# Hybrid trunk: S5, gated linear attention, Mamba, layer norm, squared-ReLU feed-forward

A Trainium2 kernel in Tile, and a series of changes to it. Each change is traced through the code, then its result is given.

The kernel runs 1024 tokens and 16 meta tokens through three mixers, an output projection, layer norm and a 4096-wide feed-forward with squared ReLU. In the projections and the feed-forward, TensorE works on operands split into a high and a low part, so that each product is three matmuls (mm3); later feed-forward pieces use a seven-product scheme (strassen_units) with intermediate sums kept in DRAM tiles. The attention and Mamba mixers go through the sequence in chunks of 128 tokens, with per-chunk buffers in hb and MS and running states in St and S2. Most weights arrive in "raw" tiles and are split into "hi" and "lo" tiles taken from a rotating list of pools. The framework places the semaphores from the tile accesses it traces, and a tile's slot passes on after the last access to that tile.

## The inputs

The reference program's inputs, by name, type and shape:

~~~text
x: float32 [1, 1024, 1024]
meta_tokens: float32 [16, 1024]
w_in: float32 [1, 1024, 3078]
hgrn_lb_logits: float32 [1, 384]
hgrn_norm_w: float32 [1, 64]
m2_conv_w: float32 [1, 4, 896]
m2_conv_b: float32 [1, 896]
m2_dt_bias: float32 [1, 6]
m2_a_log: float32 [1, 6]
m2_d: float32 [1, 6]
m2_norm_w: float32 [1, 384]
s5_a_re: float32 [1, 16, 64]
s5_a_im: float32 [1, 16, 64]
s5_log_dt: float32 [1, 16]
s5_b_re: float32 [1, 16, 64, 16]
s5_b_im: float32 [1, 16, 64, 16]
s5_c_re: float32 [1, 16, 16, 64]
s5_c_im: float32 [1, 16, 16, 64]
s5_d: float32 [1, 256]
s5_glu_w: float32 [1, 256, 256]
s5_glu_b: float32 [1, 256]
w_out: float32 [1, 1024, 1024]
ln1_g: float32 [1, 1024]
ln1_b: float32 [1, 1024]
w_mlp_in: float32 [1, 1024, 4096]
w_mlp_out: float32 [1, 4096, 1024]
ln2_g: float32 [1, 1024]
ln2_b: float32 [1, 1024]
~~~

## The kernel

This version passes the check below. Parts that the changes do not touch are left out, as marked.

~~~python
from contextlib import ExitStack
import concourse.bass as bass
import concourse.tile as tile
from concourse import mybir
from concourse._compat import with_exitstack
F32 = mybir.dt.float32
F32R = mybir.dt.float32r
I32 = mybir.dt.int32
AF = mybir.ActivationFunctionType
ALU = mybir.AluOpType
AX = mybir.AxisListType
PSUM = bass.MemoryType.PSUM
DRAM = bass.MemoryType.DRAM
D = 1024
SEQ = 1024
META = 16
NPRE = 4
T = SEQ + META
KD = D // 128
DFF = 4096
ALPHA = 2.0 ** 0.25
LN_EPS = 1e-5
RMS_EPS = 1e-6
S5_MAX_RE = -1e-4
NCH = SEQ // 128
SL = 8
SJ = T // SL
MAGIC = 1.5 * 2.0 ** 23
TWO_PI = 6.283185307179586
GELU_C = 0.7978845608028654
_PACK = [("convw", 28), ("convb", 7), ("lbl", 3), ("hnw", 1), ("s5d", 2), ("glub", 2),
         ("are", 8), ("aim", 8), ("ldt", 8), ("bre", 128), ("bim", 128), ("cre", 128), ("cim", 128),
         ("dtb", 6), ("alog", 6), ("md", 6), ("mnw", 384)]
POFF = {}
# ... lines 35 to 38 left out
NPACK = _o
HALF = SEQ // 2
# ... lines 41 to 54 left out
def tile_trunk(ctx, tc, xT, x_tok, w_vdt, w_ch, w_out, w_mi, w_mo, glu_w, pack, kconst,
               ln_gb, out, dbg=None):
    nc = tc.nc
    V, S, G, PE = nc.vector, nc.scalar, nc.gpsimd, nc.tensor
    dbg = dbg or {}
    def dump(name, ap):
        if name in dbg:
            nc.sync.dma_start(out=dbg[name], in_=ap)
    def tt(e, out, a, b, op):
        e.tensor_tensor(out=out, in0=a, in1=b, op=op)
    def mul(e, out, a, b):
        e.tensor_tensor(out=out, in0=a, in1=b, op=ALU.mult)
    def add(e, out, a, b):
        e.tensor_tensor(out=out, in0=a, in1=b, op=ALU.add)
    def sub(e, out, a, b):
        e.tensor_tensor(out=out, in0=a, in1=b, op=ALU.subtract)
    def stt(out, a, s, b, op0, op1):
        V.scalar_tensor_tensor(out=out, in0=a, scalar=s, in1=b, op0=op0, op1=op1)
    def ts(e, out, a, s1, s2=None, op0=ALU.mult, op1=None):
        if s2 is None:
            e.tensor_scalar(out=out, in0=a, scalar1=s1, scalar2=None, op0=op0)
        else:
            e.tensor_scalar(out=out, in0=a, scalar1=s1, scalar2=s2, op0=op0, op1=op1)
    def split(hi, lo, src, e=V):
        S.copy(hi, src)
        sub(e, lo, src, hi.bitcast(F32))
    def scale(out, src, col):
        S.activation(out=out, in_=src, func=AF.Identity, scale=col)
    def mm3(out, wh, wl, xh, xl, start, stop, **kw):
        PE.matmul(out, wh, xh, start=start, stop=False, **kw)
        PE.matmul(out, wh, xl, start=False, stop=False, **kw)
        PE.matmul(out, wl, xh, start=False, stop=stop, **kw)
    const = ctx.enter_context(tc.tile_pool(name="const", bufs=1))
    small = ctx.enter_context(tc.tile_pool(name="small", bufs=2))
    dram = ctx.enter_context(tc.tile_pool(name="dram", bufs=1, space=DRAM))
    sgp = ctx.enter_context(tc.tile_pool(name="sig", bufs=3, side="right"))
    cmx = ExitStack()
    cm = cmx.enter_context(tc.tile_pool(name="cm", bufs=1, side="right"))
    pk = cm.tile([128, NPACK], F32, name="pk")
    ident = const.tile([128, 128], F32, name="ident")
    kc = cm.tile([128, 706], F32, name="kc")
# ... lines 96 to 107 left out
    def rsqrt(out, x, n):
        i = small.tile([128, 8], F32, tag="rs_i", name="rs_i")
        h = small.tile([128, 8], F32, tag="rs_h", name="rs_h")
        t = small.tile([128, 8], F32, tag="rs_t", name="rs_t")
# ... lines 112 to 122 left out
    eps = const.tile([128, 2], F32, name="eps")
    V.memset(eps[:, 0:1], LN_EPS)
    V.memset(eps[:, 1:2], RMS_EPS)
    def rsqrt_log(out, x, n, scale, e):
        h = small.tile([128, 8], F32, tag="rs_h", name="rs_h")
        t = small.tile([128, 8], F32, tag="rs_t", name="rs_t")
        y = small.tile([128, 8], F32, tag="rs_i", name="rs_y")
# ... lines 130 to 140 left out
    rings = [lambda: wpool.tile([128, 512], F32, tag="raw", name="raw")]
    def load_raw(src):
        rings.append(rings.pop(0))
        raw = rings[-1]()
        nc.sync.dma_start(out=raw, in_=src)
        return raw
    def load_h(src, dst=None):
        return split_w(load_raw(src), dst)
    def split_w(raw, dst=None):
        if dst is None:
            slots.append(slots.pop(0))
            pool = slots[-1]
            hi = pool.tile([128, 512], F32R, tag="hi", name="hi")
            lo = pool.tile([128, 512], F32R, tag="lo", name="lo")
# ... lines 155 to 157 left out
        return hi, lo
    def load_w(src):
        return [load_h(src[:, 512 * j:512 * j + 512]) for j in range(2)]
    def kslices(w):
        return [[p.rearrange("p (k m) -> p k m", k=4)[:, k] for p in h] for h in w for k in range(4)]
    wpool = ctx.enter_context(tc.tile_pool(name="w", bufs=4))
    slots += [wpool] * 4
    def stage():
        return sgp.tile([128, 512], F32, tag="sig", name="sig")
# ... lines 167 to 169 left out
    for nm, n in (("x1", HALF), ("x0", H0)):
        xpool = xs_ctx.enter_context(tc.tile_pool(name=nm, bufs=1))
        xs.insert(0, [xpool.tile([128, KD, n], F32R, name=nm + p) for p in "hl"])
    def xcols(k, c0, n):
        half, o = (0, 0) if c0 < H0 else (1, H0)
        return [p[:, k, c0 - o:c0 - o + n] for p in xs[half]]
    hg = ExitStack()
    hpool = hg.enter_context(tc.tile_pool(name="hg", bufs=1, side="right", reuse_waits="tile"))
    NH = NCH // 2
    vt = [hpool.tile([128, 384], F32, name=f"v{t}") for t in range(NH + 1)]
    v_d = dram.tile([NH, 128, 384], F32, name="v_d")
    zf_d = dram.tile([128, 3, HALF], F32, name="zf_d")
    kf_d = dram.tile([128, 3, HALF], F32, name="kf_d")
    qr_d = dram.tile([128, 3, HALF], F32, name="qr_d")
    mb_small = cm.tile([128, 9, 6], F32, name="dtraw")
    G.memset(mb_small, 0.0)
    def tok(t):
        return (0, META) if t == 0 else (META + 128 * (t - 1), 128)
    stgx = ExitStack()
    stg = stgx.enter_context(tc.tile_pool(name="stg", bufs=1))
    s5 = ExitStack()
    spool = s5.enter_context(tc.tile_pool(name="s5", bufs=1))
    st0 = ExitStack()
    wv = st0.enter_context(tc.tile_pool(name="wv", bufs=1, side="right"))
    wvh = wv.tile([128, KD, 390], F32R, name="wvh")
    wvl = wv.tile([128, KD, 390], F32R, name="wvl")
    ps0 = st0.enter_context(tc.tile_pool(name="ps0", bufs=8, space=PSUM))
    pv = {t: ps0.tile([128, 512], F32, tag="pv", name="pv") for t in range(1, 9)}
    for k in range(KD):
        wr = wv.tile([128, 390], F32, tag="wvr", name="wvr", bufs=2)
        nc.sync.dma_start(out=wr, in_=w_vdt[:, k, :])
        xr = wv.tile([128, T], F32, tag="xr", name="xr", bufs=2)
# ... lines 202 to 222 left out
    p0 = ps0.tile([128, 512], F32, tag="pv", name="pv")
# ... lines 224 to 228 left out
    zq = hg.enter_context(tc.tile_pool(name="zq", bufs=1, side="right", reuse_waits="tile"))
    zf = zq.tile([128, 3, META + HALF], F32, name="zf")
    kf = zq.tile([128, 3, META + HALF], F32, name="kf")
    qr = zq.tile([128, 3, HALF], F32, name="qr")
    psM = ctx.enter_context(tc.tile_pool(name="psM", bufs=1, space=PSUM, reuse_waits="tile"))
    psG = ctx.enter_context(tc.tile_pool(name="psG", bufs=3, space=PSUM, reuse_waits="tile"))
    def pg():
        return psG.tile([128, 512], F32, tag="g", name="pg")
    def pm(tag, bufs):
        return psM.tile([128, 512], F32, tag=tag, name="pm_" + tag, bufs=bufs)
    def p_sc():
        return pm("sc", 2)
    def p_tr():
        return pm("tr", 1)
    def p_o():
        return pm("o", 2)
# ... lines 245 to 251 left out
    u_d = dram.tile([2, 128, SL, SJ], F32, name="u_d")
    y_d = dram.tile([2, 128, SL, SJ], F32, name="y_d")
    mixA_d = dram.tile([128, 3, SEQ], F32, name="mixA_d")
    mixC_d = dram.tile([128, 2, SEQ], F32, name="mixC_d")
    def exp_small(out, x):
        k = spool.tile([128, 8], F32, name="ex_k", tag="ex_k")
        r = spool.tile([128, 8], F32, name="ex_r", tag="ex_r")
# ... lines 259 to 270 left out
    def s5_params():
        n8 = lambda nm: spool.tile([128, 8], F32, name=nm)
# ... lines 273 to 328 left out
    def bc(a, shape, axes):
        for ax in axes:
            a = a.unsqueeze(ax)
        return a.to_broadcast(shape)
    S5T = {}
    def s5_small():
        cs, sn, mag, lr, li, sre, sim = s5_params()
        tmp = [spool.tile([128, 128], F32, name=f"cts{i}") for i in range(2)]
        sh = [128, 8, 16]
        bbr = spool.tile(sh, F32, name="bbr")
        bbi = spool.tile(sh, F32, name="bbi")
        cmul(V, bbr, bbi, bc(sre, sh, [2]), bc(sim, sh, [2]), pc("bre", 8), pc("bim", 8), [8, 16], tmp)
        pwr = spool.tile([128, 8, 9], F32, name="pwr")
        pwi = spool.tile([128, 8, 9], F32, name="pwi")
# ... lines 343 to 351 left out
        e8 = [spool.tile([128, 8, 1], F32, name=f"e8{i}") for i in range(6)]
# ... lines 353 to 357 left out
        rho = spool.tile([128, 8], F32, name="rho")
# ... lines 359 to 361 left out
        ncr = spool.tile([128, 8, 16], F32, name="ncr")
        ts(V, ncr, pc("cre", 8), -1.0)
        S5T.update(bbr=bbr, bbi=bbi, pwr=pwr, pwi=pwi, e8=a, rho=rho, ncr=ncr)
    def s5_tables(ct):
        i4 = slice(4 * ct, 4 * ct + 4)
        tg = [spool.tile([128, 576], F32, tag=f"ctg{i}", name=f"ctg{i}") for i in range(2)]
        er = spool.tile([128, 4, SJ + 1], F32, tag="er", name="er")
        ei = spool.tile([128, 4, SJ + 1], F32, tag="ei", name="ei")
# ... lines 370 to 382 left out
        wt = spool.tile([128, 2, 4, 8, 16], F32, tag="bufA", name="wt")
# ... lines 384 to 386 left out
        cpr = spool.tile(sh5, F32, tag="cpr", name="cpr")
        cpn = spool.tile(sh5, F32, tag="cpn", name="cpn")
# ... lines 389 to 392 left out
    def s5_weights(ct, K):
        wt, cpr, cpn = K["wt"], K["cpr"], K["cpn"]
        W = spool.tile([128, 4, 2, 128], F32, tag="W5", name="W5")
# ... lines 396 to 402 left out
        Tz = spool.tile([128, 8, 128], F32, tag="Tz", name="Tz")
        for g2 in range(2):
            KS = spool.tile([16, 4, 240], F32, tag="bufC", name="KS")
# ... lines 406 to 418 left out
    def s5_in(ct):
        U = sp2.tile([128, 8, SJ], F32, tag="U5", name="U5")
# ... lines 421 to 424 left out
    def s5_half(ct, K, U):
        W, er, ei = K["W"], K["er"], K["ei"]
        ta = spool.tile([128, 2, 4, SJ], F32, tag="bufA", name="ta5")
        tb = spool.tile([128, 2, 4, SJ], F32, tag="bufC", name="tb5")
# ... lines 429 to 446 left out
        X = ta
        V.memset(X[:, :, :, 0:1], 0.0)
        n = SJ - 1
        tg = [spool.tile([128, 576], F32, tag=f"ctg{i}", name=f"ctg{i}") for i in range(2)]
        cmul(V, X[:, 0, :, 1:SJ], X[:, 1, :, 1:SJ], z[:, 0, :, 0:n], z[:, 1, :, 0:n],
             er[:, :, 1:SJ], ei[:, :, 1:SJ], [4, n], tg)
        Y = spool.tile([128, 8, SJ], F32, tag="bufC", name="Y5")
# ... lines 454 to 466 left out
        y = sp2.tile([128, T], F32, name=f"g2{ct}")
        p = sp2.tile([128, T], F32, tag="uch", name="gp")
# ... lines 469 to 478 left out
    def s5_glu(g2):
        gw = sp2.tile([128, 2, 256], F32, name="gw")
        nc.sync.dma_start(out=gw, in_=glu_w)
        for co in range(2):
            mc = spool.tile([128, SEQ], F32, tag="bufC", name="mc")
            for tb in range(2):
# ... lines 485 to 490 left out
                sg = sp2.tile([128, 512], F32, tag="glus", name="glus")
# ... lines 492 to 495 left out
            dump(f"mixC{co}", mc)
    def ev_to(dst):
        def f(ps, c0, n):
            S.copy(dst[:, c0:c0 + n], ps)
        return f
    lb = cm.tile([128, 3], F32, name="lb")
    oml = cm.tile([128, 3], F32, name="oml")
    def hg_bounds():
        lbl = pc("lbl")
        mx = cm.tile([128, 3], F32, name="lbmx")
        ex = cm.tile([128, 3], F32, name="lbex")
        rc = cm.tile([128, 3], F32, name="lbrc")
# ... lines 508 to 515 left out
        def f(ps, c0, n):
            near = c0 < META + HALF
            a = zf[:, ct, c0:c0 + n] if near else stage()
            k = kf[:, ct, c0:c0 + n] if near else stage()
            S.activation(out=a, in_=ps, func=AF.Sigmoid)
            S.activation(out=k, in_=ps, func=AF.Sigmoid, scale=-1.0)
            S.activation(out=a, in_=a, func=AF.Identity, scale=oml[:, ct:ct + 1], bias=lb[:, ct:ct + 1])
            if not near:
                nc.sync.dma_start(out=zf_d[:, ct], in_=a)
                nc.sync.dma_start(out=kf_d[:, ct], in_=k)
        return f
    def ev_q(ct):
        def f(ps, c0, n):
            sg = stage()
            S.activation(out=sg, in_=ps, func=AF.Sigmoid)
            if c0 < META + HALF:
                mul(V, qr[:, ct], sg, ps)
            else:
                mul(V, sg, sg, ps)
                nc.sync.dma_start(out=qr_d[:, ct], in_=sg)
        return f
    def ev_u(uch):
        def f(ps, c0, n):
            j0, nj = c0 // SL, n // SL
            S.copy(uch[:, :, j0:j0 + nj], ps.rearrange("p (j s) -> p s j", s=SL))
        return f
    xb_d = dram.tile([128, 7, T], F32, name="xb_d")
    convw, convb = pc("convw", 7), pc("convb")
    def proj_xbc(ct):
        raw = stg.tile([128, T + 3], F32, tag="craw", name="craw", bufs=2)
        V.memset(raw[:, 0:3], 0.0)
        gemm_ch(14 + ct, TB3, ev_to(raw[:, 3:T + 3]))
        cv = stg.tile([128, T], F32, tag="cv", name="cv", bufs=2)
# ... lines 549 to 555 left out
    sp2 = s5.enter_context(tc.tile_pool(name="s5b", bufs=1, reuse_waits="tile"))
    hg_bounds()
    def proj_u(ct):
        uch = sp2.tile([128, SL, SJ], F32, tag="uch", name="uch")
        gemm_ch(ct, TB3, ev_u(uch))
        nc.sync.dma_start(out=u_d[ct], in_=uch)
    proj_u(0)
    U = s5_in(0)
# ... lines 564 to 570 left out
    U = s5_in(1)
# ... lines 572 to 583 left out
    mb = mbx.enter_context(tc.tile_pool(name="mb", bufs=1, side="right", reuse_waits="tile"))
    St = cm.tile([128, 3, 64], F32, name="St")
    HB = []
    hwp = [None]
    def hg_buffers(n):
        wk = ExitStack()
        hw = wk.enter_context(tc.tile_pool(name=f"hw{n}", bufs=1, side="right", reuse_waits="tile"))
        hwp[0] = hw
        HB.clear()
        for i in range(n):
            hb = dict(A=hw.tile([128, 3, 2, 128], F32, name=f"A{i}"), B=hw.tile([128, 3, 128], F32, name=f"B{i}"),
                      QK=hw.tile([128, 3, 128], F32, name=f"QK{i}"), P=hw.tile([128, 6, 64], F32, name=f"P{i}"),
                      v0=hw.tile([128, 384], F32, name=f"v0_{i}"), Py=hw.tile([128, 6, 64], F32, name=f"Py{i}"),
                      F={h: hw.tile([128, 3, 128 // h], F32, name=f"F{h}_{i}") for h in (2, 4, 8, 16, 32, 64, 128)})
# ... lines 598 to 600 left out
            G.memset(hb["v0"][64:128], 0.0)
            HB.append(hb)
        return wk
    def hw_tile(shape, tag, bufs=1):
        return hwp[0].tile(shape, F32, tag=tag, name=tag, bufs=bufs)
    hms = slice(0, 64), slice(64, 128)
    km2 = cm.tile([128, 5, 32], I32, name="km2")
    for x in range(2):
        G.tensor_copy(km2[hms[x]], km.rearrange("p (a b) -> p a b", a=5)[hms[x], :, 32 * x:32 * x + 32])
    def hg_gates(hb, c0, n):
        hb["F"][1] = zf[:, :, c0:c0 + n]
        for ct in range(3):
            scale(hb["B"][:, ct, :n], kf[:, ct, c0:c0 + n], oml[:, ct:ct + 1])
    def hg_decay(hb, h, n, with_a):
        nb = n // (2 * h)
        F = hb["F"][h][:, :, :n // h].rearrange("p c (b two) -> p c b two", two=2)
        Bv = hb["B"][:, :, :n].rearrange("p c (b two l) -> p c b two l", two=2, l=h)
        if with_a:
            for hh in range(2):
                Av = hb["A"][hms[hh], :, hh, :n].rearrange("p c (b two l) -> p c b two l", two=2, l=h)[:, :, :, 1, :]
                mul(V, Av, Av, F[hms[hh], :, :, 0:1].to_broadcast([64, 3, nb, h]))
        mul(V, Bv[:, :, :, 0, :], Bv[:, :, :, 0, :], F[:, :, :, 1:2].to_broadcast([128, 3, nb, h]))
        mul(V, hb["F"][2 * h][:, :, :nb], F[:, :, :, 0], F[:, :, :, 1])
    def hg_keys(hb, n):
        ps = p_tr()
        for ct in range(3):
            PE.transpose(ps[0:n, ct * 128:ct * 128 + 128], hb["B"][:, ct, 0:n], ident)
        kd = hw_tile([128, 384], "kd")
        S.copy(kd[0:n], ps[0:n, 0:384])
        return kd
    def hg_state_mm(kd, v, n):
        ps = p_tr()
        for ct in range(3):
            for hh in range(2):
                h = 2 * ct + hh
                PE.matmul(ps[hms[hh], ct * 64:ct * 64 + 64], kd[0:n, h * 64:h * 64 + 64], v[0:n, h * 64:h * 64 + 64],
                          start=True, stop=True, skip_group_check=True)
        return ps[:, 0:192].rearrange("p (c v) -> p c v", c=3)
    def hg_meta():
# ... lines 640 to 643 left out
        kd = hg_keys(hb, META)
        ps = hg_state_mm(kd, vt[0], META)
        V.tensor_copy(St, ps)
    def hg_prep(c):
        hb = HB[c % len(HB)]
        c0 = 128 * (c % NH)
        hg_gates(hb, META + c0, 128)
        S.copy(hb["v0"][0:64], vt[1 + c % NH][0:64])
        q = qr[:, :, c0:c0 + 128]
        for hh in range(2):
            mul(V, hb["A"][hms[hh], :, hh, :], q[hms[hh]], hb["F"][1][hms[hh]])
        mul(V, hb["QK"], q, hb["B"])
    def hg_level(c, h):
        hb = HB[c % len(HB)]
        ps = p_sc()
        if h == 64:
            for ct in range(3):
                PE.matmul(ps[0:64, ct * 128:ct * 128 + 128].rearrange("p (g l) -> p g l", g=2),
                          hb["B"][:, ct, 0:64], hb["A"][:, ct, :, 64:128], start=True, stop=True, skip_group_check=True)
            S.copy(hb["Py"][0:64], ps[0:64, 0:384].rearrange("p (h l) -> p h l", h=6))
        else:
            for ct in range(3):
                for x in range(2):
                    Av = hb["A"][:, ct, :, hms[x]].rearrange("p g (b two l) -> p g b two l", two=2, l=h)[:, :, :, 1, :]
                    PE.matmul(ps[hms[x], ct * 64:ct * 64 + 64].rearrange("p (g b l) -> p g b l", g=2, l=h),
                              hb["B"][:, ct, hms[x]], Av, start=True, stop=True, skip_group_check=True)
            src = ps[:, 0:192].rearrange("p (h b l) -> p h b l", h=6, l=h)
            dst = hb["P"].rearrange("p h (b two l) -> p h b two l", two=2, l=h)[:, :, :, 1, :]
            if h == 32:
                S.copy(hb["Py"][64:128], hb["P"][64:128])
                S.copy(dst[0:32, :, 0], src[0:32, :, 0])
                S.copy(hb["Py"][64:96, :, 32:64], src[64:96, :, 0])
            else:
                m = km2[:, h.bit_length() - 1].unsqueeze(1).to_broadcast([128, 6, 32])
                V.copy_predicated(dst, m.rearrange("p h (b l) -> p h b l", l=h), src)
        hg_decay(hb, h, 128, True)
    def hg_out(c):
        hb = HB[c % len(HB)]
        v = vt[1 + c % NH]
        po = p_o()
        for ct in range(3):
            PE.matmul(po[:, 384 + 2 * ct:386 + 2 * ct], hb["QK"][:, ct], ind2, start=(ct == 0), stop=False,
                      skip_group_check=True)
        for h in range(6):
            vs = slice(h * 64, h * 64 + 64)
            PE.matmul(po[hms[0], vs], hb["P"][:, h, :], hb["v0"][:, vs], start=False, stop=False, skip_group_check=True)
            PE.matmul(po[hms[1], vs], hb["Py"][:, h, :], v[:, vs], start=False, stop=False, skip_group_check=True)
            for x in hms:
                PE.matmul(po[x, vs], hb["A"][:, h // 2, h % 2, x], St[:, h // 2, :], start=False, stop=(h == 5),
                          skip_group_check=True)
        kd = hg_keys(hb, 128)
        ps = hg_state_mm(kd, v, 128)
        for ct in range(3):
            stt(St[:, ct], St[:, ct], hb["F"][128][:, ct, 0:1], ps[:, ct], ALU.mult, ALU.add)
        dg = small.tile([128, 6], F32, tag="dg", name="dg")
        S.copy(dg, po[:, 384:390])
        o = hw_tile([128, 6, 64], "o")
        for h in range(6):
            scale(o[:, h], v[:, h * 64:h * 64 + 64], dg[:, h:h + 1])
        add(V, o, o, po[:, 0:384].rearrange("p (h v) -> p h v", h=6))
        return o
    def hg_norm(c, o):
# ... lines 706 to 709 left out
        ms = small.tile([128, 6], F32, tag="ms", name="ms")
        rs = small.tile([128, 6], F32, tag="rs", name="rs")
# ... lines 712 to 726 left out
    sg_d = dram.tile([128, 3, SEQ], F32, name="sg_d")
    sz_d = dram.tile([128, 3, SEQ], F32, name="sz_d")
    hnw = pc("hnw")
    def ev_silu(dst, w):
        def f(ps, c0, n):
            sg = stage()
            S.activation(out=sg[:, :n], in_=ps, func=AF.Sigmoid)
            stt(sg[:, :n], sg[:, :n], w, ps, ALU.mult, ALU.mult)
            nc.sync.dma_start(out=dst[:, c0 - META:c0 - META + n], in_=sg[:, :n])
# ... lines 736 to 753 left out
    mixB_d = dram.tile([128, 3, SEQ], F32, name="mixB_d")
    f48 = lambda nm: cm.tile([128, 54], F32, name=nm)
    m54 = {}
    def mb_dt():
# ... lines 758 to 772 left out
        ae = cm.tile([128, 6], F32, name="ae")
# ... lines 774 to 788 left out
        dg = mb.tile([128, 3, 128], F32, name="diagD")
# ... lines 790 to 792 left out
    S2 = cm.tile([128, 6, 64], F32, name="S2")
    def col(nm, c):
        return m54[nm][:, 6 * c:6 * c + 6]
    def mb_keys(xb, c, n):
# ... lines 797 to 801 left out
        bt = mb.tile([128, 256], F32, tag="bt", name="bt")
        S.copy(bt[0:n], p2[0:n, 0:256])
        xd = mb.tile([128, 6, 64], F32, tag="xd", name="xd")
        xe = mb.tile([128, 6, 64], F32, tag="xe", name="xe")
# ... lines 806 to 818 left out
    def mb_meta():
        xb = mb.tile([128, 7, 128], F32, tag="xb", name="xb", bufs=2)
# ... lines 821 to 823 left out
    MS = {}
    def mb_load(c):
        c0 = META + 128 * c
        xb = mb.tile([128, 7, 128], F32, tag="xb", name="xb", bufs=2)
        nc.sync.dma_start(out=xb, in_=xb_d[:, :, c0:c0 + 128])
        MS[c] = dict(xb=xb)
    def mb_scores(c):
        m = MS[c]
        xb = m["xb"]
        L = mb.tile([128, 6, 128], F32, tag="L", name="L")
        for g in range(2):
            hs = slice(3 * g, 3 * g + 3)
            gd = mb.tile([128, 3, 128], F32, tag="gd", name="gd", bufs=2)
# ... lines 837 to 846 left out
        sc = mb.tile([128, 2, 128], F32, tag="scm", name="scm")
# ... lines 848 to 852 left out
    def mb_out(c):
        m = MS[c]
        xb, L = m["xb"], m["L"]
        xd, xe, bt = m["keys"]
        py, pf = p_o(), p_tr()
        for j in range(3):
            PE.matmul(py[:, j * 128:j * 128 + 128], xb[:, j, :], m54["diag"][:, j, :], start=(j == 0), stop=False,
                      skip_group_check=True)
        for h in range(6):
            for x in hms:
                PE.matmul(py[x, h * 64:h * 64 + 64], L[:, h, x], xd[:, h, :], start=False, stop=(h == 5),
                          skip_group_check=True)
        for g in range(2):
            PE.matmul(pf[:, g * 192:g * 192 + 192], xb[:, 5 + g, :],
                      S2[:, 3 * g:3 * g + 3].rearrange("p h v -> p (h v)"), start=(g == 0), stop=(g == 1),
                      skip_group_check=True)
        sh6 = [128, 6, 64]
        y = mb.tile(sh6, F32, tag="y", name="y", bufs=3)
# ... lines 871 to 876 left out
    def mb_norm(c):
        m = MS[c]
        yf = m["y"].rearrange("p h v -> p (h v)")
        sz = mb.tile([128, 3, 128], F32, tag="sz", name="sz")
# ... lines 881 to 885 left out
        sq = mb.tile([128, 384], F32, tag="sqm", name="sqm")
        ms = small.tile([128, 2], F32, tag="msm", name="msm")
        rs = small.tile([128, 2], F32, tag="rsm", name="rsm")
# ... lines 889 to 907 left out
    def mamba(c):
        return [lambda: mb_load(c), lambda: mb_scores(c), lambda: mb_out(c), lambda: mb_norm(c), lambda: mb_final(c)]
    POS = [0, 1, 2, 4, 5, 6, 3, 7]
    def hk(half, j, k):
        p = h1[half][j]
        return p[k // 2][:, k % 2] if k < 4 else p[2][:, k - 4]
    def mix_in(half, k):
        src_d, o = ((mixA_d, 0), (mixB_d, 3), (mixC_d, 6))[k // 3]
        raw = load_raw(src_d[:, k - o, HALF * half:HALF * half + HALF])
        split(hk(half, 0, POS[k]), hk(half, 1, POS[k]), raw)
    def accumulate(t, dh, lhs, w, first, c0=0, nc_=512):
        cs = slice(512 * dh + c0, 512 * dh + c0 + nc_)
        ps = p_o()[:, 0:nc_]
# ... lines 921 to 925 left out
        else:
            add(V, acc[t][:, cs], acc[t][:, cs], ps)
    def wout_units(half, ks, first, t_outer=False, load=True):
        us = []
        wd = {}
        def one(t, dh):
            if dh not in wd:
                wd[dh] = []
                for k in ks:
                    if load and dh == 0:
                        mix_in(half, k)
                    wd[dh].append(load_h(w_out[k][:, 512 * dh:512 * dh + 512]))
            if first and dh == 0:
                nc.sync.dma_start(out=acc[t], in_=x_tok[t * 128:(t + 1) * 128, :])
            tk = slice((t % NH) * 128, (t % NH) * 128 + 128)
            accumulate(t, dh, [(hk(half, 0, POS[k])[:, tk], hk(half, 1, POS[k])[:, tk]) for k in ks], wd[dh], first)
        ts_ = range(NH * half, NH * half + NH)
        order = [(t, dh) for t in ts_ for dh in range(2)] if t_outer else [(t, dh) for dh in range(2) for t in ts_]
        return [lambda t=t, dh=dh: one(t, dh) for t, dh in order]
    def part_stats(x, st, j, n=512):
        V.bn_stats(out=st[:, j], in_=x[:, n * j:n * j + n])
    def layer_norm(x, st=None, nv=768, vs=None):
        if st is None:
            st = small.tile([128, 2, 6], F32, tag="bst", name="bst")
            for j in range(2):
                part_stats(x, st, j)
        mv = small.tile([128, 2], F32, tag="mv", name="mv")
        V.bn_aggr(out=mv, in_=st.rearrange("p a b -> p (a b)"))
        rs = small.tile([128, 1], F32, tag="lrs", name="lrs")
        rsqrt_log(rs, mv[:, 1:2], 1, 1.0, 0)
        nm = small.tile([128, 1], F32, tag="lnm", name="lnm")
# ... lines 957 to 966 left out
    def load_gb(j0):
        for j in range(2):
            nc.sync.dma_start(out=gb[:, j], in_=ln_gb[j0 + j:j0 + j + 1, :].to_broadcast([128, D]))
    b_d = [dram.tile([128, KD, HALF], F32, name=f"b_d{h}") for h in range(2)]
    def h1_transpose(t):
        half, tt_ = t // 4, t % 4
        for q in range(2):
            ps = p_sc()
            for j in range(4):
                k = 4 * q + j
                PE.transpose(ps[:, j * 128:j * 128 + 128], acc[t][:, k * 128:k * 128 + 128], ident)
            pv4 = ps.rearrange("p (k t) -> p k t", k=4)
            cs = slice(tt_ * 128, tt_ * 128 + 128)
            for p, k0, n in (((0, 0, 2), (1, 2, 2)), ((2, 0, 4),))[q]:
                split(h1[half][0][p][:, :, cs], h1[half][1][p][:, :, cs], pv4[:, k0:k0 + n])
            sg = stage()
            S.copy(sg, ps)
            nc.sync.dma_start(out=b_d[half][:, 4 * q:4 * q + 4, cs], in_=sg.rearrange("p (k t) -> p k t", k=4))
    NF = 4
    NP = DFF // 128 // NF
    seen = set()
    def ff_tiles(half):
        ffp[half].append(ffp[half].pop(0))
        p = ffp[half][-1]
        return (p.tile([128, 512], F32R, tag="fh", name="fh"), p.tile([128, 512], F32R, tag="fl", name="fl"))
# ... lines 992 to 999 left out
    def relu2(r, ps):
        S.activation(out=r, in_=ps, func=AF.Relu)
        S.activation(out=r, in_=r, func=AF.Square)
    def down(fs, wd, t, dh, *part):
        tk = slice((t % NH) * 128, (t % NH) * 128 + 128)
        accumulate(t, dh, [(f[0][:, tk], f[1][:, tk]) for f in fs], wd, (t, dh) not in seen, *part)
        seen.add((t, dh))
    def up_units(p, halves, fs, blk=HALF):
        us = []
        ws = {}
        def one(j, half, c0, n):
            if j not in ws:
                ws[j] = kslices(load_w(w_mi[p * NF + j]))
            if c0 == 0:
                fs[half][j] = ff_tiles(half)
            up(ws[j], fs[half][j], half, c0, n)
        for j0 in range(0, NF, 2):
            for half in halves:
                for c0 in range(0, HALF, blk):
                    for j in (j0, j0 + 1):
                        us.append(lambda j=j, half=half, c0=c0: one(j, half, c0, blk))
        return us
    def down_units(p, halves, fs, last=()):
        us = []
        wd = {}
        def one(t, dh):
            if dh not in wd:
                wd[dh] = [load_h(w_mo[p * NF + j][:, 512 * dh:512 * dh + 512]) for j in range(NF)]
            down([fs[t // 4][j] for j in range(NF)], wd[dh], t, dh)
        ts_ = [t for h in halves for t in range(4 * h, 4 * h + 4)]
        if last and len(halves) == 1:
            for t in ts_:
                us += [lambda t=t: one(t, 0), lambda t=t: one(t, 1), lambda t=t: finish(t)]
        else:
            for dh in range(2):
                for t in ts_:
                    us.append(lambda t=t, dh=dh: one(t, dh))
                    if dh == 1 and t // 4 in last:
                        us.append(lambda t=t: finish(t))
        return us
    def piece(p, halves, last=(), blk=HALF):
        fs = {h: [None] * NF for h in halves}
        return up_units(p, halves, fs, blk) + down_units(p, halves, fs, last)
    T_d = {n: dram.tile([128, 2, 4, HALF], F32, name=f"T_d{n}") for n in (1, 3, 4)}
    strm = {}
    def stream(n):
        strm[n] = h1_tiles(h1p, "h1a", range(2))
        for i in range(2):
            for j in range(2):
                nc.sync.dma_start(out=strm[n][j][i].bitcast(F32), in_=T_d[n][:, j, 2 * i:2 * i + 2])
    def row_sums(t2h, t2l, pool):
        def away(n, k, x):
            o = [pool.tile([128, 512], F32R, tag=g, name=g) for g in ("fh", "fl")]
            split(*o, x)
            for j in range(2):
                nc.sync.dma_start(out=T_d[n][:, j, k], in_=o[j].bitcast(F32))
        def fetch(half, k):
            b = arp.tile([128, 512], F32, tag="ar", name="ar")
            nc.sync.dma_start(out=b, in_=b_d[half][:, k])
            return b
        b, t1, t2 = [], [], []
        def fetch3(k):
            b.append((fetch(0, k + 4), fetch(0, k)))
        def third(k):
            sub(V, b[k][1], b[k][0], b[k][1])
            away(3, k, b[k][1])
        def first(k):
            t1.append(fetch(0, k))
            b11 = arp.tile([128, 512], F32, tag="tw", name="b11", bufs=2)
            nc.sync.dma_start(out=b11, in_=b_d[1][:, k])
            sub(V, t1[k], t1[k], b11)
            away(1, k, t1[k])
        def second(k):
            t2.append(fetch(0, k + 4))
            sub(V, t2[k], t2[k], t1[k])
            split(t2h[k], t2l[0][:, k], t2[k])
        def fourth(k):
            sub(V, t2[k], load_raw(b_d[1][:, k + 4]), t2[k])
            away(4, k, t2[k])
        def units(f):
            return [lambda k=k: f(k) for k in range(4)]
        return units(fetch3) + units(third), units(first) + [lambda: stream(1)] + units(second), units(fourth)
    def up_strassen(js, A, t2, again, ahead, beside):
        us = []
        W, S1, ps = {}, {}, {}
        ij = range(2)
        def raw(f, i, kh):
            return load_raw(w_mi[js[2 * f + i]][:, 512 * kh:512 * kh + 512])
        def rows(n):
            if n == "2":
                return [[t2[0][k], t2[1][:, k]] for k in range(4)]
            if n in "134":
                return [[strm[int(n)][j][k // 2][:, k % 2] for j in range(2)] for k in range(4)]
            half, k0 = {"11": (1, 0), "21": (1, 4), "22": (0, 4)}[n]
            return [[hk(half, j, k0 + k) for j in range(2)] for k in range(4)]
# ... lines 1095 to 1099 left out
        def tile_(f, half, i):
            A[js[2 * f + i], half] = a = arp.tile([128, 512], F32, tag="ar", name="ar")
            return a
        bank = {}
        def go(key, w, n, start, after):
            def f(i):
                if start:
                    bank[key, i] = {"a": pg, "b": (pg, p_tr)[i], "c": p_sc}[key]()
                ps[i] = bank[key, i]
                prod(i, w, n, start)
                after(i, ps[i])
            return [lambda i=i: f(i) for i in ij]
        def w5():
            W["s1"] = []
            for i in ij:
                S1[i] = arp.tile([128, 512], F32, tag="tw", name="tw", bufs=2)
# ... lines 1116 to 1124 left out
        def w6():
            for i in ij:
                W["s2"].append(split_w(S1[i]))
# ... lines 1128 to 1142 left out
        def w4():
            W["22"] = [split_w(raw(1, i, 1)) for i in ij]
        def keep(f, half):
            return lambda i, p: S.copy(tile_(f, half, i), p)
        def total(f, half):
            def g(i, p):
                a = A[js[2 * f + i], half]
                add(V, a, a, p)
                relu2(a, a)
            return g
# ... lines 1153 to 1162 left out
    def strassen_units(fs, ts_, keep, b_op, sums=None, again=False, beside=()):
# ... lines 1164 to 1168 left out
        def a_(i, f, tb):
            t0 = ts_[tb][0]
            c0 = 128 * (t0 % NH)
            return A[fs[f][i], t0 // NH][:, c0:c0 + n]
        def up_one(j, half):
            if j not in ws:
                ws[j] = kslices(load_w(w_mi[j]))
            ps = pg()
            w = ws[j]
            for k in range(KD):
                mm3(ps, w[k][0], w[k][1], hk(half, 0, k), hk(half, 1, k), k == 0, k == KD - 1)
            A[j, half] = arp.tile([128, 512], F32, tag="ar", name="ar")
            relu2(A[j, half], ps)
# ... lines 1182 to 1189 left out
        def op_tiles():
            stq.append(stq.pop(0))
            return [stq[-1].tile([128, 512], F32R, tag=g, name=g) for g in ("fh", "fl")]
        def op(tiles):
            res = wide(op_tiles)
            for o, x in zip(res, tiles):
                split(*o, x)
            return res
        def rows(i, f, dh):
            return load_raw(w_mo[fs[f][i]][:, 512 * dh:512 * dh + 512])
        def w_op(name, raw):
            O[name] = [split_w(raw(i), d) for i, d in zip(ij, b_op(name))]
        def prod(name, ps, t, start=True):
# ... lines 1203 to 1218 left out
        def prep2():
            O["a2"] = op([a_(i, 1, 0) for i in ij])
        def ahead2():
            w_op("b2", lambda i: rows(i, 1, 0))
        def prep5():
# ... lines 1224 to 1227 left out
        def ahead5():
            def t1(i):
                T[i] = arp.tile([128, 512], F32, tag="tw", name="tw", bufs=m) if keep else tw[i]
# ... lines 1231 to 1233 left out
        def prep3():
            U = raws["U"]
            for i in ij:
                sub(V, U[i], U[i], a_(i, 0, 0))
                sub(V, a_(i, 1, 0), a_(i, 1, 0), U[i])
            O["a3"] = op([a_(i, 1, 0) for i in ij])
            w_op("b3", r22)
        def prep1():
            O["a1"] = op([a_(i, 0, 0) for i in ij])
            if keep:
                ahead1()
        def ahead1():
            w_op("b1", lambda i: rows(i, 0, 0))
        def prep6():
            O["a6"] = op(raws["U"])
            def t2(i):
                sub(V, T[i], r22(i), T[i])
                return T[i]
            w_op("b6", t2)
# ... lines 1253 to 1263 left out
            def t4(i):
                sub(V, T[i], rows(i, 1, 0), T[i])
                return T[i]
            w_op("b4", t4)
        def one2(t):
            ps = pg()
            prod("2", ps, t)
            into(ts_[0][t], 0, ps)
        def one5(t):
            bank["c", t] = pg()
            prod("5", bank["c", t], t)
            into(ts_[1][t], 1, bank["c", t])
        def one3(t):
            prod("3", bank["c", t], t, False)
            into(ts_[0][t], 1, bank["c", t])
        def one1(t):
            bank[t] = p_sc() if t % 2 == 0 else p_o()
            prod("1", bank[t], t)
            into(ts_[0][t], 0, bank[t])
        def more(name, t, tb, dh):
            prod(name, bank[t], t, False)
            into(ts_[tb][t], dh, bank[t])
        js = fs[0] + fs[1]
        ahead = [ahead2, ahead5]
        if sums is not None:
            us += up_strassen(js, A, sums, again, ahead, list(beside))
        else:
            for j0 in range(0, len(js), 2):
                for half in halves:
                    us += [lambda j=j, half=half: up_one(j, half) for j in js[j0:j0 + 2]]
            us[-2:] = [ahead1, us[-2], ahead2, us[-1]]
        nts = range(nt)
        ones = [prep1] + [lambda t=t: one1(t) for t in nts]
        if not keep:
            us += ones + [ahead5]
        us.append(prep2)
        us += [lambda t=t: one2(t) for t in nts]
        us += [prep5, lambda: one5(0), prep3]
        for t in nts[1:]:
            us += [lambda t=t: one5(t), lambda t=t: one3(t - 1)]
        us.append(lambda: one3(nt - 1))
        if keep:
            us += ones
        for prep, name, tb, dh in ((prep6, "6", 0, 1), (prep7, "7", 1, 1), (prep4, "4", 1, 0)):
            us.append(prep)
            us += [lambda t=t, name=name, tb=tb, dh=dh: more(name, t, tb, dh) for t in nts]
        return us
    def run(*streams):
        n = max(len(x) for x in streams)
        pos = [0] * len(streams)
        for i in range(1, n + 1):
            for j, x in enumerate(streams):
                while pos[j] < len(x) * i // n:
                    x[pos[j]]()
                    pos[j] += 1
    def finish(t):
        layer_norm(acc[t])
        nc.sync.dma_start(out=out[t * 128:(t + 1) * 128, :], in_=acc[t])
    def norm1(t):
        layer_norm(acc[t], None, D)
        dump(f"h1_{t}", acc[t])
# ... lines 1325 to 1340 left out
    ffp = [[ctx.enter_context(tc.tile_pool(name="ff", bufs=4, reuse_waits="tile"))], None]
    gbp = ctx.enter_context(tc.tile_pool(name="gb", bufs=1, reuse_waits="tile"))
    gb = gbp.tile([128, 2, D], F32, tag="gb", name="gb")
    w2 = [ctx.enter_context(tc.tile_pool(name="w2", bufs=2, reuse_waits="tile"))] * 2
    h1p = ctx.enter_context(tc.tile_pool(name="h1a", bufs=1, reuse_waits="tile"))
    def h1_tiles(pool, name, only=None):
        return [[pool.tile([128, (2, 2, 4)[i], 512], F32R, tag=f"{name}{j}{i}", name=f"{name}{j}{i}")
                 for i in (range(3) if only is None else only)] for j in range(2)]
    h1 = [h1_tiles(h1p, "h1a"), None]
    accp = ctx.enter_context(tc.tile_pool(name="acc", bufs=1, reuse_waits="tile"))
    acc = [accp.tile([128, D], F32, name=f"acc{t}") for t in h0]
    slots += [ctx.enter_context(tc.tile_pool(name="w3", bufs=2, reuse_waits="tile"))] * 2 + w2
# ... lines 1353 to 1377 left out
    h1q = ctx.enter_context(tc.tile_pool(name="h1b", bufs=1, side="right", reuse_waits="tile"))
    h1[1] = h1_tiles(h1q, "h1b")
    acc += [h1q.tile([128, D], F32, name=f"acc{t}") for t in h1_]
    ffp[1] = [ctx.enter_context(tc.tile_pool(name="ff2", bufs=2, side="right", reuse_waits="tile"))] * 2
    stq = [ffp[0][0], ffp[0][0], ffp[1][0]]
    arx = ExitStack()
    arp = arx.enter_context(tc.tile_pool(name="ar", bufs=8, side="right", reuse_waits="tile"))
    t2h = [arp.tile([128, 512], F32R, tag="t2h", name="t2h", bufs=4) for k in range(4)]
    ff2 = ffp[1][0]
    t2l = []
    sums = row_sums(t2h, t2l, ff2)
    run(wout_units(1, (6, 7, 0, 1, 2, 3, 4, 5), True), sums[0])
    run(sum([[lambda t=t: norm1(t), lambda t=t: h1_transpose(t)] for t in h1_], []), pre[cut:])
    t2l.append(gbp.tile([128, 4, 512], F32R, tag="gb", name="t2l"))
    t2l = t2l[0]
    ffp[1] = [ffp[0][0]]
    order, p0 = iter("u u f u f u f f d d s n d n d n d n d d d".split()), piece(0, [1])
    for c in order:
        (p0 if c in "ud" else sums[1]).pop(0)()
    for p in range(NPRE, NP):
        js = list(range(NF * p, NF * p + NF))
        for f in strassen_units((js[:2], js[2:]), (list(h0), list(h1_)), True, lambda name: [None] * 2, (t2h, t2l), p < NP - 1,
                                sums[2] if p == NPRE else ()):
            f()
    gb = gbp.tile([128, 2, D], F32, tag="gb", name="gb2")
    load_gb(2)
    rings_t2 = lambda: arp.tile([128, 512], F32, tag="t2h", name="raw", bufs=4)
    rings.append(rings_t2)
    tw = sum([[x[:, 0], x[:, 1]] for x in [h1p.tile([128, 2, 512], F32, tag=f"h1a0{i}", name="tw4") for i in range(2)]], [])
    b4 = [h1p.tile([128, 4, 512], F32R, tag=f"h1a{j}2", name="b4") for j in range(2)]
    us = strassen_units((list(range(NF, 2 * NF)), list(range(2 * NF, 3 * NF))), ([4, 5], [6, 7]), False,
                        lambda name: [[x[:, j] for x in b4] for j in range(4)] if name in ("b1", "b3", "b7") else [None] * 4)
    run(us, [lambda t=t: finish(t) for t in h0])
    rings[:] = [f for f in rings if f is not rings_t2]
    arx.close()
    ffp[1] = [ff2] * 2 + [ctx.enter_context(tc.tile_pool(name="ff3", bufs=2, side="right", reuse_waits="tile"))] * 2
    slots += [ctx.enter_context(tc.tile_pool(name="w4", bufs=2, side="right", reuse_waits="tile"))] * 2
    fs = {1: [None] * NF}
    for f in up_units(NPRE - 1, [1], fs):
        f()
    fs = fs[1]
# ... lines 1419 to 1421 left out
    stp = ctx.enter_context(tc.tile_pool(name="stat", bufs=1, side="right", reuse_waits="tile"))
    st = stp.tile([128, NH, 4, 6], F32, name="stat")
# ... lines 1424 to 1434 left out
def _layout(inputs):
# ... lines 1436 to 1450 left out
    glu = c(f["s5_glu_w"][0].reshape(2, 128, 256).transpose(1, 0, 2))
    def rows(a):
        return np.broadcast_to(a.reshape(1, -1), (128, a.size))
    def st(a):
        return a.reshape(8, 128, -1).transpose(1, 0, 2).reshape(128, -1)
# ... lines 1456 to 1486 left out
def kernel(**inputs):
# ... lines 1488 to 1491 left out
    aps = {k: nc.dram_tensor(k, a.shape, mybir.dt.from_np(a.dtype), kind="ExternalInput").ap()
           for k, a in arrays.items()}
    out = nc.dram_tensor("out", (SEQ, D), F32, kind="ExternalOutput").ap()
# ... lines 1495 to 1499 left out
~~~

## The check

Each version is built for the chip and then run in the instruction-level simulator with its race detector on. The run must end, and the outputs must be finite and agree with the reference within bounds. A version can fail by a data race (a PSUM bank conflict among them), a semaphore race, a deadlock, NaN or inf, wrong values, a read of memory that it has not written, or a refusal by the build. The simulator fills memory that was never written with NaN and refuses most reads of bytes that still belong to an earlier tile. Tile gives a tile its slot at its first write; tiles of one tag take their slots in the order in which the code first writes them, while other ready work may be reordered; a deadlock over slots is found when the kernel is built.

## Change 1, to the kernel above

This one passes the check and is taken as given; a later change starts from it.

~~~diff
--- before.py
+++ after.py
@@ -592,21 +592,16 @@
         HB.clear()
         for i in range(n):
             hb = dict(A=hw.tile([128, 3, 2, 128], F32, name=f"A{i}"), B=hw.tile([128, 3, 128], F32, name=f"B{i}"),
-                      QK=hw.tile([128, 3, 128], F32, name=f"QK{i}"), P=hw.tile([128, 6, 64], F32, name=f"P{i}"),
-                      v0=hw.tile([128, 384], F32, name=f"v0_{i}"), Py=hw.tile([128, 6, 64], F32, name=f"Py{i}"),
+                      QK=hw.tile([128, 3, 128], F32, name=f"QK{i}"), P=hw.tile([128, 6, 128], F32, name=f"P{i}"),
                       F={h: hw.tile([128, 3, 128 // h], F32, name=f"F{h}_{i}") for h in (2, 4, 8, 16, 32, 64, 128)})
             G.memset(hb["A"][0:64, :, 1, :], 0.0)
             G.memset(hb["A"][64:128, :, 0, :], 0.0)
             G.memset(hb["P"], 0.0)
-            G.memset(hb["v0"][64:128], 0.0)
             HB.append(hb)
         return wk
     def hw_tile(shape, tag, bufs=1):
         return hwp[0].tile(shape, F32, tag=tag, name=tag, bufs=bufs)
     hms = slice(0, 64), slice(64, 128)
-    km2 = cm.tile([128, 5, 32], I32, name="km2")
-    for x in range(2):
-        G.tensor_copy(km2[hms[x]], km.rearrange("p (a b) -> p a b", a=5)[hms[x], :, 32 * x:32 * x + 32])
     def hg_gates(hb, c0, n):
         hb["F"][1] = zf[:, :, c0:c0 + n]
         for ct in range(3):
@@ -648,34 +643,28 @@
         hb = HB[c % len(HB)]
         c0 = 128 * (c % NH)
         hg_gates(hb, META + c0, 128)
-        S.copy(hb["v0"][0:64], vt[1 + c % NH][0:64])
         q = qr[:, :, c0:c0 + 128]
         for hh in range(2):
             mul(V, hb["A"][hms[hh], :, hh, :], q[hms[hh]], hb["F"][1][hms[hh]])
         mul(V, hb["QK"], q, hb["B"])
     def hg_level(c, h):
         hb = HB[c % len(HB)]
+        nbc = 64 // h
         ps = p_sc()
-        if h == 64:
-            for ct in range(3):
-                PE.matmul(ps[0:64, ct * 128:ct * 128 + 128].rearrange("p (g l) -> p g l", g=2),
-                          hb["B"][:, ct, 0:64], hb["A"][:, ct, :, 64:128], start=True, stop=True, skip_group_check=True)
-            S.copy(hb["Py"][0:64], ps[0:64, 0:384].rearrange("p (h l) -> p h l", h=6))
+        for ct in range(3):
+            Av = hb["A"][:, ct].rearrange("p g (b two l) -> p g b two l", two=2, l=h)[:, :, :, 1, :]
+            PE.matmul(ps[:, ct * 128:ct * 128 + 128].rearrange("p (g b l) -> p g b l", g=2, l=h),
+                      hb["B"][:, ct, :], Av, start=True, stop=True, skip_group_check=True)
+        src = ps[:, 0:384].rearrange("p (h b l) -> p h b l", h=6, l=h)
+        dst = hb["P"].rearrange("p h (b two l) -> p h b two l", two=2, l=h)[:, :, :, 1, :]
+        if h >= 32:
+            for b in range(nbc):
+                rows = slice(2 * h * b, 2 * h * b + h)
+                S.copy(dst[rows, :, b], src[rows, :, b])
         else:
-            for ct in range(3):
-                for x in range(2):
-                    Av = hb["A"][:, ct, :, hms[x]].rearrange("p g (b two l) -> p g b two l", two=2, l=h)[:, :, :, 1, :]
-                    PE.matmul(ps[hms[x], ct * 64:ct * 64 + 64].rearrange("p (g b l) -> p g b l", g=2, l=h),
-                              hb["B"][:, ct, hms[x]], Av, start=True, stop=True, skip_group_check=True)
-            src = ps[:, 0:192].rearrange("p (h b l) -> p h b l", h=6, l=h)
-            dst = hb["P"].rearrange("p h (b two l) -> p h b two l", two=2, l=h)[:, :, :, 1, :]
-            if h == 32:
-                S.copy(hb["Py"][64:128], hb["P"][64:128])
-                S.copy(dst[0:32, :, 0], src[0:32, :, 0])
-                S.copy(hb["Py"][64:96, :, 32:64], src[64:96, :, 0])
-            else:
-                m = km2[:, h.bit_length() - 1].unsqueeze(1).to_broadcast([128, 6, 32])
-                V.copy_predicated(dst, m.rearrange("p h (b l) -> p h b l", l=h), src)
+            lv = h.bit_length() - 1
+            m = km[:, lv * 64:lv * 64 + 64].unsqueeze(1).to_broadcast([128, 6, 64])
+            V.copy_predicated(dst, m.rearrange("p h (b l) -> p h b l", l=h), src)
         hg_decay(hb, h, 128, True)
     def hg_out(c):
         hb = HB[c % len(HB)]
@@ -685,12 +674,10 @@
             PE.matmul(po[:, 384 + 2 * ct:386 + 2 * ct], hb["QK"][:, ct], ind2, start=(ct == 0), stop=False,
                       skip_group_check=True)
         for h in range(6):
-            vs = slice(h * 64, h * 64 + 64)
-            PE.matmul(po[hms[0], vs], hb["P"][:, h, :], hb["v0"][:, vs], start=False, stop=False, skip_group_check=True)
-            PE.matmul(po[hms[1], vs], hb["Py"][:, h, :], v[:, vs], start=False, stop=False, skip_group_check=True)
-            for x in hms:
-                PE.matmul(po[x, vs], hb["A"][:, h // 2, h % 2, x], St[:, h // 2, :], start=False, stop=(h == 5),
-                          skip_group_check=True)
+            o = po[:, h * 64:h * 64 + 64]
+            PE.matmul(o, hb["P"][:, h, :], v[:, h * 64:h * 64 + 64], start=False, stop=False, skip_group_check=True)
+            PE.matmul(o, hb["A"][:, h // 2, h % 2, :], St[:, h // 2, :], start=False, stop=(h == 5),
+                      skip_group_check=True)
         kd = hg_keys(hb, 128)
         ps = hg_state_mm(kd, v, 128)
         for ct in range(3):
@@ -859,9 +846,8 @@
             PE.matmul(py[:, j * 128:j * 128 + 128], xb[:, j, :], m54["diag"][:, j, :], start=(j == 0), stop=False,
                       skip_group_check=True)
         for h in range(6):
-            for x in hms:
-                PE.matmul(py[x, h * 64:h * 64 + 64], L[:, h, x], xd[:, h, :], start=False, stop=(h == 5),
-                          skip_group_check=True)
+            PE.matmul(py[:, h * 64:h * 64 + 64], L[:, h, :], xd[:, h, :], start=False, stop=(h == 5),
+                      skip_group_check=True)
         for g in range(2):
             PE.matmul(pf[:, g * 192:g * 192 + 192], xb[:, 5 + g, :],
                       S2[:, 3 * g:3 * g + 3].rearrange("p h v -> p (h v)"), start=(g == 0), stop=(g == 1),
@@ -1065,9 +1051,7 @@
             away(3, k, b[k][1])
         def first(k):
             t1.append(fetch(0, k))
-            b11 = arp.tile([128, 512], F32, tag="tw", name="b11", bufs=2)
-            nc.sync.dma_start(out=b11, in_=b_d[1][:, k])
-            sub(V, t1[k], t1[k], b11)
+            sub(V, t1[k], t1[k], load_raw(b_d[1][:, k]))
             away(1, k, t1[k])
         def second(k):
             t2.append(fetch(0, k + 4))
~~~

## Change 2, to the kernel above

~~~diff
--- before.py
+++ after.py
@@ -598,7 +598,6 @@
             G.memset(hb["A"][0:64, :, 1, :], 0.0)
             G.memset(hb["A"][64:128, :, 0, :], 0.0)
             G.memset(hb["P"], 0.0)
-            G.memset(hb["v0"][64:128], 0.0)
             HB.append(hb)
         return wk
     def hw_tile(shape, tag, bufs=1):
~~~

The change removes the memset that clears partitions 64 to 127 of each hb["v0"] in hg_buffers. Two things are to be checked: whether every partition of hb["v0"] that the matmul into po[hms[0], vs] reads has been written before hg_out, and whether rows 64 to 127 of hb["P"] and hb["v0"] together contribute nothing to po[hms[0], vs].

hg_buffers takes `v0=hw.tile([128, 384], F32, name=f"v0_{i}")`, which spans 128 partitions. With the memset gone, its one writer is hg_prep's `S.copy(hb["v0"][0:64], vt[1 + c % NH][0:64])`, which covers partitions 0 to 63. The reader in hg_out is the matmul into po[hms[0], vs], whose moving operand `hb["v0"][:, vs]` spans all 128. Partitions 64 to 127, 1536 bytes each, are never written as v0; they keep what an earlier tile left in that memory. The first such read comes in the first hg_out, at h = 0; the simulator refuses a read of bytes that still belong to an earlier tile.

By the TensorE page of the Trainium skill a matmul computes lhsT.T @ rhs, so this one sums over 128 keys. Rows 64 to 127 of hb["P"] do not stay zero: hg_level stores the second half's scores there, and `S.copy(hb["Py"][64:128], hb["P"][64:128])` picks them up for the other matmul. The zeros in v0 alone kept those scores out of po[hms[0], vs]. A chip would therefore add scores times leftover bytes, a second fault; the refused read comes first.

Verdict: it reads memory that it has not written, or goes out of bounds.

Result: the version read memory that it had not written, or went out of bounds.

~~~text
RuntimeError: Attempt to read data for sbuf tensor v0_0_2254 (id: 235) accessed memory that's potentially conflicting with
  - ctg1_1603 (line 450, id: 169)
~~~

## Change 3, on top of change 1

~~~diff
--- before.py
+++ after.py
@@ -846,8 +846,9 @@
             PE.matmul(py[:, j * 128:j * 128 + 128], xb[:, j, :], m54["diag"][:, j, :], start=(j == 0), stop=False,
                       skip_group_check=True)
         for h in range(6):
-            PE.matmul(py[:, h * 64:h * 64 + 64], L[:, h, :], xd[:, h, :], start=False, stop=(h == 5),
-                      skip_group_check=True)
+            for x in hms:
+                PE.matmul(py[x, h * 64:h * 64 + 64], L[:, h, x], xd[:, h, :], start=False, stop=(h == 5),
+                          skip_group_check=True)
         for g in range(2):
             PE.matmul(pf[:, g * 192:g * 192 + 192], xb[:, 5 + g, :],
                       S2[:, 3 * g:3 * g + 3].rearrange("p h v -> p (h v)"), start=(g == 0), stop=(g == 1),
@@ -1051,7 +1052,9 @@
             away(3, k, b[k][1])
         def first(k):
             t1.append(fetch(0, k))
-            sub(V, t1[k], t1[k], load_raw(b_d[1][:, k]))
+            b11 = arp.tile([128, 512], F32, tag="tw", name="b11", bufs=2)
+            nc.sync.dma_start(out=b11, in_=b_d[1][:, k])
+            sub(V, t1[k], t1[k], b11)
             away(1, k, t1[k])
         def second(k):
             t2.append(fetch(0, k + 4))
~~~

The change splits mb_out's product of L and xd into two matmuls of 64 output partitions each, and loads first's b11 operand into a "tw" tile of arp. Two things are to be checked: whether both halves of py add onto the sum opened by the diagonal matmuls, and whether the two "tw" slots are released in the order in which b11 and later tiles claim them.

py is one p_o() tile of 512 fp32 columns, one bank. Three diagonal matmuls write columns 0 to 383 on 128 partitions, and only j == 0 has start=True. By the PSUM page of the Trainium skill, that clears the bank's written bits in the quadrants it writes, and each matmul sets the bits of its own columns; after j == 2 all 384 are set in four quadrants. The new matmuls cover partitions 0 to 63 and 64 to 127, two whole quadrants each, over six blocks of 64 columns with start=False. All twelve add, and L[:, h, x] still sums 128 keys.

Tag "tw" has bufs=2. first(k) runs four times, and the sub in the same call is b11's only reader, traced before the next b11 is asked for. That sub needs an "ar" tile: fetch3 took all eight slots, and third(0) to third(3), traced earlier in sums[0], end their use. All four b11 precede the strassen loop, so w5's S1 and later T tiles claim slots that no b11 holds through a later reader.

Verdict: it passes the check.

Result: the version passed the check.

## Change 4, to the kernel above

~~~diff
--- before.py
+++ after.py
@@ -1019,12 +1019,16 @@
                     for j in (j0, j0 + 1):
                         us.append(lambda j=j, half=half, c0=c0: one(j, half, c0, blk))
         return us
-    def down_units(p, halves, fs, last=()):
+    def down_units(p, halves, fs, last=(), ahead=False):
         us = []
         wd = {}
+        def fetch(dh):
+            wd[dh] = [load_h(w_mo[p * NF + j][:, 512 * dh:512 * dh + 512]) for j in range(NF)]
+        if ahead:
+            us.append(lambda: fetch(0))
         def one(t, dh):
             if dh not in wd:
-                wd[dh] = [load_h(w_mo[p * NF + j][:, 512 * dh:512 * dh + 512]) for j in range(NF)]
+                fetch(dh)
             down([fs[t // 4][j] for j in range(NF)], wd[dh], t, dh)
         ts_ = [t for h in halves for t in range(4 * h, 4 * h + 4)]
         if last and len(halves) == 1:
@@ -1037,9 +1041,10 @@
                     if dh == 1 and t // 4 in last:
                         us.append(lambda t=t: finish(t))
         return us
-    def piece(p, halves, last=(), blk=HALF):
+    def piece(p, halves, last=(), blk=HALF, ahead=False):
         fs = {h: [None] * NF for h in halves}
-        return up_units(p, halves, fs, blk) + down_units(p, halves, fs, last)
+        us, ds = up_units(p, halves, fs, blk), down_units(p, halves, fs, last, ahead)
+        return us[:-1] + ds[:1] + us[-1:] + ds[1:] if ahead else us + ds
     T_d = {n: dram.tile([128, 2, 4, HALF], F32, name=f"T_d{n}") for n in (1, 3, 4)}
     strm = {}
     def stream(n):
@@ -1052,33 +1057,34 @@
             o = [pool.tile([128, 512], F32R, tag=g, name=g) for g in ("fh", "fl")]
             split(*o, x)
             for j in range(2):
-                nc.sync.dma_start(out=T_d[n][:, j, k], in_=o[j].bitcast(F32))
+                S.dma_start(out=T_d[n][:, j, k], in_=o[j].bitcast(F32))
         def fetch(half, k):
             b = arp.tile([128, 512], F32, tag="ar", name="ar")
             nc.sync.dma_start(out=b, in_=b_d[half][:, k])
             return b
-        b, t1, t2 = [], [], []
-        def fetch3(k):
-            b.append((fetch(0, k + 4), fetch(0, k)))
-        def third(k):
-            sub(V, b[k][1], b[k][0], b[k][1])
-            away(3, k, b[k][1])
+        t1, t2 = [], []
+        def fetch11(k):
+            b = arp.tile([128, 512], F32, tag="tw", name="b11", bufs=2)
+            nc.sync.dma_start(out=b, in_=b_d[1][:, k])
+            return b
         def first(k):
             t1.append(fetch(0, k))
-            b11 = arp.tile([128, 512], F32, tag="tw", name="b11", bufs=2)
-            nc.sync.dma_start(out=b11, in_=b_d[1][:, k])
-            sub(V, t1[k], t1[k], b11)
+            sub(V, t1[k], t1[k], fetch11(k))
             away(1, k, t1[k])
         def second(k):
             t2.append(fetch(0, k + 4))
             sub(V, t2[k], t2[k], t1[k])
             split(t2h[k], t2l[0][:, k], t2[k])
+        def third(k):
+            b = fetch11(k)
+            sub(V, b, t2[k], b)
+            away(3, k, b)
         def fourth(k):
             sub(V, t2[k], load_raw(b_d[1][:, k + 4]), t2[k])
             away(4, k, t2[k])
         def units(f):
             return [lambda k=k: f(k) for k in range(4)]
-        return units(fetch3) + units(third), units(first) + [lambda: stream(1)] + units(second), units(fourth)
+        return units(first), [lambda: stream(1)], units(second), units(third), units(fourth)
     def up_strassen(js, A, t2, again, ahead, beside):
         us = []
         W, S1, ps = {}, {}, {}
@@ -1386,18 +1392,19 @@
     ff2 = ffp[1][0]
     t2l = []
     sums = row_sums(t2h, t2l, ff2)
-    run(wout_units(1, (6, 7, 0, 1, 2, 3, 4, 5), True), sums[0])
+    for f in wout_units(1, (6, 7, 0, 1, 2, 3, 4, 5), True):
+        f()
     run(sum([[lambda t=t: norm1(t), lambda t=t: h1_transpose(t)] for t in h1_], []), pre[cut:])
     t2l.append(gbp.tile([128, 4, 512], F32R, tag="gb", name="t2l"))
     t2l = t2l[0]
     ffp[1] = [ffp[0][0]]
-    order, p0 = iter("u u f u f u f f d d s n d n d n d n d d d".split()), piece(0, [1])
-    for c in order:
-        (p0 if c in "ud" else sums[1]).pop(0)()
+    p0 = piece(0, [1], (), HALF, True)
+    for c in "u u f u w f u f f d d s n d n t d n t d n t d t d d".split():
+        (p0 if c in "udw" else sums["fsn".index(c)] if c != "t" else sums[3]).pop(0)()
     for p in range(NPRE, NP):
         js = list(range(NF * p, NF * p + NF))
         for f in strassen_units((js[:2], js[2:]), (list(h0), list(h1_)), True, lambda name: [None] * 2, (t2h, t2l), p < NP - 1,
-                                sums[2] if p == NPRE else ()):
+                                sums[4] if p == NPRE else ()):
             f()
     gb = gbp.tile([128, 2, D], F32, tag="gb", name="gb2")
     load_gb(2)
~~~

The change derives third from t2 and b11, moves it beside piece(0), issues away's DMAs from S, and fetches the first down weights before the last up unit. Two things are to be checked: whether third(k) gives T_d[3] its former difference before fourth(k) overwrites t2[k], and whether fetch(0)'s weights leave the last up unit the "raw", "hi" and "lo" slots it needs.

second(k) leaves b_d[0][k + 4] - t1[k] in t2[k], and t1[k] is b_d[0][k] - b_d[1][k]. third(k) loads b_d[1][:, k] into b and runs `sub(V, b, t2[k], b)`, which gives b_d[0][k + 4] - b_d[0][k] up to fp32 rounding, the former T_d[3] value. In the order string the four "t" stand after two, three, four and four "n", so t2[k] is ready each time. fourth is sums[4], passed only to strassen_units after that loop; its write of t2[k] is traced behind third's read.

slots has eight entries: wpool four times, w3 twice, w2 twice, equal to each pool's bufs. fetch(0) takes four successive entries and the last up unit the next two, so never one that wd[0] holds. Those two wait only for weights whose readers are traced in earlier units. Each "raw" tile of piece(0) goes to split_w inside its own load_h, so a later claim of its slot waits for nothing traced behind that claim. fetch(1) comes with the fifth "d", behind all four readers of wd[0]. Each "tw" tile that fetch11 takes is likewise read in its own unit. On S, away's DMAs wait for the split traced before them, so they close no cycle.

Verdict: it passes the check.

Result: the version passed the check.
